# A change to a kernel

A Trainium2 kernel in raw Bass. Each change is traced through the code before it is run; then its result is given, and at the end why.

## The inputs

From the reference program:

~~~python
D_MODEL = 1024
BATCH = 1
SEQ = 128
DEPTH = 1
DEC_BATCH = 1
DEC_SEQ = 512
PAST_LEN = 256
GRID_W = 64
GLA_HEADS = 4
GLA_DK = 64
GLA_DV = 128
GLA_QK = GLA_HEADS * GLA_DK
GLA_V = GLA_HEADS * GLA_DV
GLA_LOWRANK = 16
GLA_GATE_NORM = 16.0
GLA_CHUNK = 64
NA_HEADS = 8
NA_HD = 64
NA_W = NA_HEADS * NA_HD
NA_WIN_ROWS = 8
NA_WIN_COLS = 16
D_FF = 2816
CONV_W = 3
EPS = 1e-6
Q_BLOCK = 128
IN_SIZES = (GLA_QK, GLA_QK, GLA_V, GLA_V, GLA_LOWRANK, GLA_LOWRANK, NA_W, NA_W, NA_W, D_MODEL, D_MODEL)
D_IN = sum(IN_SIZES)
kernel_name = 'hybrid_gla_natten_prefix_dit_step'
_drawn_inputs = setup_inputs
def setup_inputs(seed: int = 0) -> dict:
    key = jax.random.key(seed)
    ks = jax.random.split(key, 28)
    nrm = lambda kk, shape, s=1.0: jax.random.normal(kk, shape, jnp.float32) * s
    gain = lambda kk, shape: 1.0 + 0.02 * jax.random.normal(kk, shape, jnp.float32)
    L = DEPTH
    return {
        'x_prompt': nrm(ks[0], (BATCH, SEQ, D_MODEL)),
        'x_sample': nrm(ks[1], (DEC_BATCH, DEC_SEQ, D_MODEL)),
        'c': nrm(ks[2], (DEC_BATCH, D_MODEL)),
        'cache_na_k': nrm(ks[3], (DEC_BATCH, L, PAST_LEN, NA_HEADS, NA_HD)),
        'cache_na_v': nrm(ks[4], (DEC_BATCH, L, PAST_LEN, NA_HEADS, NA_HD)),
        'state_gla_fwd': nrm(ks[5], (DEC_BATCH, L, GLA_HEADS, GLA_DK, GLA_DV), 2.0),
        'state_gla_bwd': nrm(ks[6], (DEC_BATCH, L, GLA_HEADS, GLA_DK, GLA_DV), 2.0),
        'c_ctx': nrm(ks[7], (D_MODEL,)),
        'w_ada': nrm(ks[8], (L, D_MODEL, 6 * D_MODEL), 0.3 * D_MODEL ** -0.5),
        'b_ada': nrm(ks[9], (L, 6 * D_MODEL), 0.02),
        'g_norm_mix': gain(ks[10], (L, D_MODEL)),
        'w_in': nrm(ks[11], (L, D_MODEL, D_IN), D_MODEL ** -0.5),
        'w_alpha_fwd': nrm(ks[12], (L, GLA_LOWRANK, GLA_QK), GLA_LOWRANK ** -0.5),
        'b_alpha_fwd': nrm(ks[13], (L, GLA_QK), 0.1),
        'w_alpha_bwd': nrm(ks[14], (L, GLA_LOWRANK, GLA_QK), GLA_LOWRANK ** -0.5),
        'b_alpha_bwd': nrm(ks[15], (L, GLA_QK), 0.1),
        'g_gla_norm': gain(ks[16], (L, GLA_DV)),
        'g_q_norm': gain(ks[17], (L, NA_HD)),
        'g_k_norm': gain(ks[18], (L, NA_HD)),
        'rpb': nrm(ks[19], (L, NA_HEADS, 2 * NA_WIN_ROWS - 1, 2 * NA_WIN_COLS - 1), 0.1),
        'w_gla_o': nrm(ks[20], (L, GLA_V, D_MODEL), GLA_V ** -0.5),
        'w_na_o': nrm(ks[21], (L, NA_W, D_MODEL), NA_W ** -0.5),
        'w_out': nrm(ks[22], (L, D_MODEL, D_MODEL), D_MODEL ** -0.5),
        'g_norm_ffn': gain(ks[23], (L, D_MODEL)),
        'w_up': nrm(ks[24], (L, D_MODEL, 2 * D_FF), D_MODEL ** -0.5),
        'w_conv': nrm(ks[25], (L, CONV_W, 2 * D_FF), CONV_W ** -0.5),
        'b_conv': nrm(ks[26], (L, 2 * D_FF), 0.02),
        'w_down': nrm(ks[27], (L, D_FF, D_MODEL), D_FF ** -0.5),
    }
def setup_inputs(seed=0):
    import zlib
    import numpy as np
    out = dict(_drawn_inputs(seed))
    spreads = {}
    factors = {'cache_na_k': 8.0,
     'cache_na_v': 7.984,
     'state_gla_fwd': 8.0,
     'state_gla_bwd': 8.0,
     'g_gla_norm': 37.787,
     'g_q_norm': 8.0,
     'g_k_norm': 8.049,
     'rpb': 8.0,
     'w_na_o': 2.776,
     'g_norm_ffn': 8.0,
     'b_conv': 8.0}
    for name, (base, spread) in spreads.items():
        noise = np.random.default_rng([zlib.crc32(name.encode()), seed]).standard_normal(out[name].shape)
        drawn = base * np.exp(spread * noise) if base else spread * noise
        out[name] = __import__('jax').numpy.asarray(drawn.astype(out[name].dtype))
    for name, factor in factors.items():
        out[name] = (out[name] * factor).astype(out[name].dtype)
    return out
~~~

## The kernel

This version passes the check below. Parts that the changes do not touch are left out, as marked.

~~~python
from contextlib import ExitStack
import concourse.bass as bass
from concourse import mybir
P = 128
F32 = mybir.dt.float32
F32R = mybir.dt.float32r
U8 = mybir.dt.uint8
I32 = mybir.dt.int32
ACT = mybir.ActivationFunctionType
ALU = mybir.AluOpType
AX = mybir.AxisListType
D = 1024
NK = D // P
SAMPLE, CONTEXT = 512, 128
TOK = SAMPLE + CONTEXT
NT = TOK // P
HALF = TOK // 2
BANK = 512
PAST = 256
GH, DK, DV = 4, 64, 128
NH, HD = 8, 64
GRID_W, ROWS = 64, 8
GC = 16
WR, WC = 8, 16
D_FF = 2816
NF = D_FF // P
EPS = 1e-6
MASKED = -8e30
IN_Z = 1536
IN_NA, IN_MGLA, IN_MNA = 1568, 3104, 4128
C_Z = 0
C_GLA = 1
C_NA = C_GLA + 12
C_MG = C_NA + 12
C_POST = C_MG + 8
C_OUT = C_POST + 16
C_UP = C_OUT + 8
C_DOWN = C_UP + 2 * NF
DOWN_K = [8, 7, 7]
ADA_FIRST = 16
ADA_SLOTS = 6
ADA_HI = 4
ADA_LAG = 2
ADA_REST = 48 - ADA_FIRST
# ... lines 45 to 47 left out
KEYS = [(0, 2, 384), (0, 3, 0), (1, 3, 0), (2, 2, 640)]
N_LEVEL = 8
def hybrid_dit_step(nc, x_prompt, x_sample, c, cache_k, cache_v, state_f, state_b, c_ctx, w_ada, b_ada,
# ... lines 51 to 53 left out
    with ExitStack() as ctx:
        base = 16512
        def at(name, offset, shape, dt=F32):
            return nc.alloc_sbuf_tensor_at(name, [P] + list(shape), dt, offset=base + offset)
        def sem(name):
            return ctx.enter_context(nc.semaphore(name))
        ident = at("ident", 0, [P])
# ... lines 61 to 63 left out
        mod = at("mod", 3072, [48, 2])
        a1 = at("a1", 3456, [NK, 2])
        a2 = at("a2", 3456, [NK, 2])
# ... lines 67 to 70 left out
        RAW = 3712
# ... lines 72 to 74 left out
        H = RAW + 24576
        h_hi = at("h_hi", H, [NK, TOK], F32R)
        h_lo = at("h_lo", H + 20480, [NK, TOK], F32R)
        R = H + 40960
# ... lines 79 to 83 left out
        xT = at("xT", R + 107616, [NK, TOK])
        x_sq = at("x_sq", R + 87136, [2, TOK])
        rstd = at("rstd", R + 92256, [TOK])
        h_t = at("h_t", R + 94816, [TOK])
        h_f = at("h_f", R + 97376, [2, TOK])
        cond_sig = at("cond_sig", R + 102496, [2 * NK])
        cond = at("cond", R + 102560, [2, NK])
        rpb_rows = at("rpb_rows", R + 0, [NH, ROWS, 31])
# ... lines 92 to 105 left out
        Y = at("Y", R + 87040, [4, NT, P + 1])
        U = at("U", R + 97376, [12, TOK])
        A = at("A", R + 107616, [2, NT, 2, P])
        kt = at("kt", R + 97376, [2, NT, 256])
        S = at("S", R + 87040, [2, 4, 2, DV])
# ... lines 111 to 125 left out
        bias = at("bias", R + 88064, [2, 896])
# ... lines 127 to 146 left out
        zeros = at("zeros", R + 67584, [HALF])
        x2 = at("x2", R + 123008, [NK, TOK])
        rstd2 = at("rstd2", R + 0, [TOK])
        h2_t = at("h2_t", R + 2560, [TOK])
        h2_f = at("h2_f", R + 5120, [2, TOK])
        ua = at("ua", R + 0, [TOK + 3])
        ug = at("ug", R + 2592, [TOK + 3])
        ca = at("ca", R + 5184, [TOK + 1])
# ... lines 155 to 157 left out
        yT = at("yT", R + 0, [2, TOK])
        y_tok = at("y_tok", R + 5120, [2, NT, P])
        PJ = ctx.enter_context(nc.psum_tensor("PJ", [P, 4 * BANK], F32))
        PA = ctx.enter_context(nc.psum_tensor("PA", [P, 4 * BANK], F32))
        def halves(ps, pair):
            return ps[:, pair * 2 * BANK:(pair + 1) * 2 * BANK].rearrange("p (b n) -> p b n", b=2)[:, :, 0:HALF]
        def by_half(t):
            return t.rearrange("p (b n) -> p b n", b=2)
# ... lines 166 to 173 left out
        hi_done, lo_done, slot_freed = sem("hi_done"), sem("lo_done"), sem("slot_freed")
# ... lines 175 to 177 left out
        xt_ps, xt_cp, xt_sq, xt_st = sem("xt_ps"), sem("xt_cp"), sem("xt_sq"), sem("xt_st")
        kct_ps, kct_cp = sem("kct_ps"), sem("kct_cp")
        rows_set, mod_ps, mod_set, a1_set = sem("rows_set"), sem("mod_ps"), sem("mod_set"), sem("a1_set")
        rs_ln, rs_done = sem("rs_ln"), sem("rs_done")
        ht_set, hf_set, hhi_set, hlo_set = sem("ht_set"), sem("hf_set"), sem("hhi_set"), sem("hlo_set")
        bias8_set = sem("bias8_set")
        tile_ready, tile_freed = sem("tile_ready"), sem("tile_freed")
        la_ps, la_abs, la_exp, la_ln, la_min, la_sub, la_sum = (sem(n) for n in (
# ... lines 186 to 207 left out
        xc_in = [sem("xc_in0"), sem("xc_in1")]
        out_ps, xc_ps, xc_cp, x2_set, x2_sqd, x2_st, zero_set = (sem(n) for n in (
            "out_ps", "xc_ps", "xc_cp", "x2_set", "x2_sqd", "x2_st", "zero_set"))
        rs2_ln, rs2_done, h2t_set, h2f_set, h2hi_set, h2lo_set, pad_set = (sem(n) for n in (
            "rs2_ln", "rs2_done", "h2t_set", "h2f_set", "h2hi_set", "h2lo_set", "pad_set"))
        up_ps, ua_set, ug_set, ca_step, cg_step, silu_set, prod_set, acthi_set, actlo_set = (sem(n) for n in (
            "up_ps", "ua_set", "ug_set", "ca_step", "cg_step", "silu_set", "prod_set", "acthi_set", "actlo_set"))
        dn_ps, y_set, yt_ps, y_cp, y_stored = (sem(n) for n in ("dn_ps", "y_set", "yt_ps", "y_cp", "y_stored"))
        w_in_v = w_in[0].rearrange("(k p) n -> p k n", p=P)
        w_ada_v = w_ada[0].rearrange("(k p) n -> p k n", p=P)
        w_go_v = w_gla_o[0].rearrange("(k p) n -> p k n", p=P)
# ... lines 219 to 223 left out
        ys_v = y_sample[0].rearrange("(t p) d -> p t d", p=P)
# ... lines 225 to 227 left out
            def chunk(slot, n, src, col, free, k=8, src2=None):
                if free is not None:
                    sp.wait_ge(lo_done, free)
                    sp.sem_inc(slot_freed, 1)
                if src2 is None:
                    sp.dma_start(wraw[:, slot, 0:4, :], src[:, n:n + 4, bass.ds(col, P)]).then_inc(raw_in[slot], 16)
                    sp.dma_start(wraw[:, slot, 4:k, :], src[:, n + 4:n + k, bass.ds(col, P)]).then_inc(raw_in[slot], 16)
                else:
                    sp.dma_start(wraw[:, slot, 0:4, :], src[:, 0:4, bass.ds(col, P)]).then_inc(raw_in[slot], 16)
                    sp.dma_start(wraw[:, slot, 4:8, :], src2[:, 0:4, bass.ds(col, P)]).then_inc(raw_in[slot], 16)
            def ada_piece(at_, q):
                return w_ada_v[:, 2 * q:2 * q + 2, at_:at_ + 4 * P] if isinstance(at_, int) else \
                    w_ada_v[:, 2 * q:2 * q + 2, bass.ds(at_, 4 * P)]
# ... lines 241 to 262 left out
            def ada_rest_piece(a, at_):
                sp.dma_start(ada_rest[:, a, :, :], ada_piece(at_, a)).then_inc(ada2_in[a], 16)
# ... lines 265 to 296 left out
            def lo(slot, ready, k=8):
                pool.wait_ge(hi_done, ready)
                pool.tensor_tensor(wlo[:, slot, 0:k, :], wraw[:, slot, 0:k, :],
                                   whi[:, slot, 0:k, :].bitcast(F32), ALU.subtract).then_inc(lo_done, 1)
# ... lines 301 to 349 left out
        def _(pe):
            def project(slot, ready, hi, lo, ps, pair, k0=0, k1=8, w0=0, start=True, stop=True, done=None):
                if ready is not None:
                    pe.wait_ge(lo_done, ready)
                for k in range(k0, k1):
                    for b in range(2):
                        out = ps[:, (2 * pair + b) * BANK:(2 * pair + b) * BANK + HALF]
                        tok = slice(b * HALF, (b + 1) * HALF)
                        pe.matmul(out, whi[:, slot, w0 + k, :], hi(k)[:, tok], start=start and k == k0, stop=False)
                        pe.matmul(out, whi[:, slot, w0 + k, :], lo(k)[:, tok], start=False, stop=False)
                    for b in range(2):
                        out = ps[:, (2 * pair + b) * BANK:(2 * pair + b) * BANK + HALF]
                        tok = slice(b * HALF, (b + 1) * HALF)
                        mm = pe.matmul(out, wlo[:, slot, w0 + k, :], hi(k)[:, tok], start=False, stop=stop and k == k1 - 1)
                if done is not None:
                    mm.then_inc(done, 1)
# ... lines 366 to 372 left out
            def x_stats(f):
                pe.wait_ge(xt_sq, f + 1)
                for b in range(2):
                    mm = pe.matmul(PJ[:, b * BANK:b * BANK + HALF], ones[:, :], x_sq[:, f % 2, b * HALF:(b + 1) * HALF],
                                   start=f == 0, stop=f == NK - 1)
                mm.then_inc(xt_st, 1)
            def modulation(out, w_hi, w_lo, q):
                for k in range(2):
                    pe.matmul(out, cond4[:, 2 * q + k, :], w_hi[:, k, :], start=q == 0 and k == 0, stop=False)
                    mm = pe.matmul(out, cond4[:, 2 * q + k, :], w_lo[:, k, :], start=False, stop=q == 3 and k == 1)
                return mm
            for f in range(NK + ADA_LAG):
                if f < NK:
                    if f == 1:
                        pe.wait_ge(cvec_done, 1)
                    if f >= 2:
                        pe.wait_ge(xt_cp, f - 1)
                    for t in range(NT):
                        tr = pe.transpose(PA[:, (f % 2) * 1024 + t * P:(f % 2) * 1024 + (t + 1) * P],
                                          x_rows[:, t, f * P:(f + 1) * P], ident[:, :])
                    tr.then_inc(xt_ps, 1)
                if 1 <= f <= NK:
                    x_stats(f - 1)
                if f >= ADA_LAG:
                    if f == ADA_LAG:
                        pe.wait_ge(cond_done, 3)
                    for a in (2 * (f - ADA_LAG), 2 * (f - ADA_LAG) + 1):
                        pe.wait_ge(ada_lod, a + 1)
                        if a % 4 == 0 and a >= 8:
                            pe.wait_ge(rows_set, a // 4 - 1)
# ... lines 403 to 440 left out
            def next_bank():
                n = bank_seq[0]
                bank_seq[0] += 1
                if n >= 4:
                    pe.wait_ge(lv_cp, n - 3)
                return (n % 4) * BANK
            def v_rows():
                pe.wait_ge(tile_freed, 9)
                pe.wait_ge(la_abs, 4)
                pe.wait_ge(la_min, 4)
                for t in range(NT):
                    at_ = next_bank()
                    for f in range(4):
                        tr = pe.transpose(PA[:, at_ + f * P:at_ + (f + 1) * P], U[:, 4 + f, t * P:(t + 1) * P], ident[:, :])
                    tr.then_inc(vt_ps, 1)
            def level(n):
                w = n % 2
                pe.wait_ge(lv_set, n + 1)
                for r in range(2):
                    for t0 in (0, 2, 4):
                        at_ = next_bank()
                        for t in range(t0, min(t0 + 2, NT)):
                            for dt in range(2):
                                o = at_ + ((t - t0) * 2 + dt) * P
                                mm = pe.matmul(PA[:, o:o + P], lvl[64 * r:64 * r + 64, w, 2 + dt, t * P:(t + 1) * P],
                                               lvl[64 * r:64 * r + 64, w, dt, t * P:(t + 1) * P], start=True, stop=True)
                        mm.then_inc(lv_ps, 1)
            def key_rows():
                for d in range(2):
                    pe.wait_ge(lv_set, N_LEVEL + d + 1)
                    for t0 in (0, 2, 4):
                        at_ = next_bank()
                        for t in range(t0, min(t0 + 2, NT)):
                            for dt in range(2):
                                o = at_ + ((t - t0) * 2 + dt) * P
                                tr = pe.transpose(PA[:, o:o + P], lvl[:, d, 2 + dt, t * P:(t + 1) * P], ident[:, :])
                        tr.then_inc(kt_ps, 1)
# ... lines 478 to 612 left out
            def rest(j, pieces_):
                for a in pieces_:
                    pe.wait_ge(ada2_lod, j * 4 + (a + 1))
                    modulation(PA[0:4, 1024:1536], ada_rest_hi[:, a % 2], ada_rest_lo[:, a], a).then_inc(ada2_used, 1)
# ... lines 617 to 630 left out
                mm.then_inc(ada2_ps, 1)
            pe.wait_ge(mixlo_set, NK)
            pe.wait_ge(ada2_cp, NK)
            pe.wait_ge(zero_set, 2)
            for b in range(2):
                pe.matmul(PA[:, (2 + b) * BANK:(2 + b) * BANK + HALF], ones[:, :], zeros[:, :], start=True, stop=False)
            def x2_stats(slot, stop):
                for b in range(2):
                    mm = pe.matmul(PA[:, (2 + b) * BANK:(2 + b) * BANK + HALF], ones[:, :],
                                   x2_sq[:, slot, b * HALF:(b + 1) * HALF], start=False, stop=stop)
                mm.then_inc(x2_st, 1)
            mh = lambda k: mix_hi[:, k, :]
            ml = lambda k: mix_lo[:, k, :]
            with pe.Fori(0, 4) as i:
                for b in range(2):
                    if b == 0:
                        pe.wait_ge(x2_set, i * 2)
                    project((b + 1) % 2, i * 2 + (C_OUT + b + 1), mh, ml, PJ, b, done=out_ps)
                    pe.wait_ge(xc_in[b], i * 32 + 32)
                    pe.wait_ge(xc_cp, i * 2 + b)
# ... lines 651 to 654 left out
                    x2_stats((b + 1) % 2, False)
            pe.wait_ge(x2_sqd, NK)
            x2_stats(1, True)
            pe.wait_ge(h2lo_set, NK)
            with pe.Fori(0, NF) as j:
                pe.wait_ge(ua_set, j)
                project(1, j * 2 + (C_UP + 1), hh, hl, PJ, 0, done=up_ps)
                pe.wait_ge(ug_set, j)
                project(0, j * 2 + (C_UP + 2), hh, hl, PJ, 1, done=up_ps)
            pe.wait_ge(actlo_set, NF)
            with pe.Fori(0, 4) as i:
                for b in range(2):
                    pe.wait_ge(y_set, i * 2)
                    k0 = 0
                    for q in range(3):
                        n = 3 * b + q
                        project((n + 1) % 2, i * 6 + (C_DOWN + n + 1), lambda k, k0=k0: act_hi[:, k0 + k, :],
                                lambda k, k0=k0: act_lo[:, k0 + k, :], PJ, b, k1=DOWN_K[q],
                                start=q == 0, stop=q == 2, done=dn_ps)
                        k0 += DOWN_K[q]
                        if n == 3:
                            pe.wait_ge(y_set, i * 2 + 1)
                            pe.wait_ge(y_cp, i * 2)
                            for t in range(NT):
                                tr = pe.transpose(PA[:, t * P:(t + 1) * P], yT[:, 0, t * P:(t + 1) * P], ident[:, :])
                            tr.then_inc(yt_ps, 1)
                pe.wait_ge(y_set, i * 2 + 2)
                for t in range(NT):
                    tr = pe.transpose(PA[:, 1024 + t * P:1024 + (t + 1) * P], yT[:, 1, t * P:(t + 1) * P], ident[:, :])
                tr.then_inc(yt_ps, 1)
        def level_view(x, w):
            return lvl[:, x[0], 2 * x[1]:2 * x[1] + 2, :].rearrange("p d (t a b c) -> p (d t a) b c", t=NT, b=2, c=w)
        def y_view(d):
            return Y[:, 2 * d:2 * d + 2, :, :].rearrange("p d t n -> p (d t) n")
        @block.scalar
        def _(act):
            def on_constant():
                act.wait_ge(const_set, 4)
            def hi(slot, loaded):
                act.wait_ge(raw_in[slot], loaded * 32)
                act.activation(whi[:, slot, :, :], wraw[:, slot, :, :], ACT.Copy).then_inc(hi_done, 1)
            conv = w_conv[0].rearrange("t (r n) -> t r n", n=P)
            act.dma_start(vec_rows[V_C:V_C + 8, 1, :], c[0].rearrange("(r n) -> r n", n=P)).then_inc(cvec_in, 16)
            act.dma_start(vec_rows[V_CCTX:V_CCTX + 8, 1, :], c_ctx.rearrange("(r n) -> r n", n=P)).then_inc(cvec_in, 16)
            act.dma_start(pick[0:4, :], tables[0:4, 1280:1282]).then_inc(tab_in, 16)
# ... lines 700 to 707 left out
            act.activation(cond_sig[:, :], vec[:, 1, V_C:V_C + 16], ACT.Sigmoid).then_inc(cond_sg, 1)
            act.wait_ge(const_set, 4)
            for f in range(NK + ADA_LAG):
                if f < NK:
                    act.wait_ge(xt_cp, f + 1)
                    if f >= 2:
                        act.wait_ge(xt_st, f - 1)
                    act.activation(x_sq[:, f % 2, :], xT[:, f, :], ACT.Square).then_inc(xt_sq, 1)
                if f >= ADA_LAG:
                    for a in (2 * (f - ADA_LAG), 2 * (f - ADA_LAG) + 1):
                        act.wait_ge(ada_in[a % ADA_SLOTS], 16 * (a // ADA_SLOTS + 1))
                        if a >= ADA_HI:
                            act.wait_ge(ada_used, a - ADA_HI + 1)
                        act.activation(ada_hi[:, a % ADA_HI], ada_first[:, a % ADA_SLOTS], ACT.Copy).then_inc(ada_hid, 1)
            act.wait_ge(xt_st, NK)
            act.activation(by_half(rstd[:, :]), halves(PJ, 0), ACT.Ln, bias=eps[:, :], scale=1.0 / D).then_inc(rs_ln, 1)
            act.wait_ge(rs_ln, 1)
            act.activation(rstd[:, :], rstd[:, :], ACT.Exp, scale=-0.5).then_inc(rs_done, 1)
            act.wait_ge(kct_ps, 1)
            act.activation(kcT[:, :, :].rearrange("p a b -> p (a b)"), PA[:, 0:1024], ACT.Copy).then_inc(kct_cp, 1)
            act.wait_ge(rpb_moved, 16 * GC)
            act.dma_start(window[:, :], tables[:, 384:384 + 896]).then_inc(mask_in, 16)
            act.dma_start(level_mask[:, :, :].bitcast(I32), level_masks).then_inc(mask_in, 16)
            hi(0, 1)
            for k in range(NK):
                act.wait_ge(hf_set, k + 1)
                act.activation(h_hi[:, k, :], h_f[:, k % 2, :], ACT.Copy).then_inc(hhi_set, 1)
            hi(1, 1)
            act.wait_ge(bias8_set, 1)
            act.wait_ge(tile_ready, 1)
# ... lines 738 to 790 left out
            def gla_square(hd):
                act.activation(og_sq[:, hd % 2, :], oT[:, hd, :], ACT.Square).then_inc(og_sqd, 1)
# ... lines 793 to 854 left out
            def rest_hi(j, a):
                act.wait_ge(ada2_in[a], j * 16 + 16)
                act.wait_ge(ada2_used, j * 4 + max(a - 1, 0))
                act.activation(ada_rest_hi[:, a % 2], ada_rest[:, a], ACT.Copy).then_inc(ada2_hid, 1)
# ... lines 859 to 872 left out
            with act.Fori(0, 4) as i:
                for b in range(2):
                    act.wait_ge(out_ps, i * 2 + (b + 1))
                    hi((b + 1) % 2, i + (26 + b))
                    on_constant()
                    act.wait_ge(xc_ps, i * 2 + (b + 1))
                    act.activation(x2[:, bass.ds(i * 2 + b, 1), :], PA[:, 0:TOK].unsqueeze(1), ACT.Copy).then_inc(xc_cp, 1)
                    on_constant()
                    act.wait_ge(x2_set, i * 2 + (b + 1))
                    act.wait_ge(x2_st, i * 2 + b)
                    act.activation(x2_sq[:, b:b + 1, :], x2[:, bass.ds(i * 2 + b, 1), :], ACT.Square).then_inc(x2_sqd, 1)
            act.wait_ge(x2_st, NK + 1)
            act.activation(by_half(rstd2[:, :]), halves(PA, 1), ACT.Ln, bias=eps[:, :], scale=1.0 / D).then_inc(rs2_ln, 1)
            act.wait_ge(rs2_ln, 1)
            act.activation(rstd2[:, :], rstd2[:, :], ACT.Exp, scale=-0.5).then_inc(rs2_done, 1)
            for k in range(NK):
                act.wait_ge(h2f_set, k + 1)
                act.activation(h_hi[:, k, :], h2_f[:, k % 2, :], ACT.Copy).then_inc(h2hi_set, 1)
            act.wait_ge(pad_set, 2)
            with act.Fori(0, NF) as j:
                for b, (u, step, done) in enumerate(((ua, ca_step, ua_set), (ug, cg_step, ug_set))):
# ... lines 894 to 904 left out
                act.activation(act_hi[:, bass.ds(j, 1), 0:SAMPLE], ca[:, 0:SAMPLE].unsqueeze(1), ACT.Copy)
                act.activation(act_hi[:, bass.ds(j, 1), SAMPLE:TOK], ca[:, SAMPLE + 1:TOK + 1].unsqueeze(1), ACT.Copy)\
                   .then_inc(acthi_set, 1)
            def down(i, last):
                for n in range(6):
                    act.wait_ge(dn_ps, i * 6 + (n + 1))
                    if not (last and n >= 4):
                        hi((n + 1) % 2, i * 3 + ((C_DOWN + 2 + n) // 2 + 1))
                    if n in (3, 5):
                        b = 0 if n == 3 else 1
                        act.wait_ge(yt_ps, i * 2 + (b + 1))
                        act.wait_ge(y_stored, i * 64)
                        act.activation(y_tok[:, b, :, :].rearrange("p t n -> p (t n)"), PA[:, b * 1024:b * 1024 + TOK],
                                       ACT.Copy).then_inc(y_cp, 1)
                        act.wait_ge(y_cp, i * 2 + (b + 1))
                        act.dma_start(ys_v[:, :, bass.ds(i * 256 + b * P, P)], y_tok[:, b, 0:4, :]).then_inc(y_stored, 16)
                        act.dma_start(y_prompt[0][:, bass.ds(i * 256 + b * P, P)], y_tok[:, b, 4, :]).then_inc(y_stored, 16)
            with act.Fori(0, 3) as i:
                down(i, False)
            down(3, True)
            act.wait_ge(y_stored, 16 * 16)
            act.wait_ge(ko_stored, 4 * 16)
            act.wait_ge(s_stored, 2 * 16)
            act.wait_ge(nv_stored, 16)
        @block.vector
        def _(dve):
            def bc(ap, shape):
                return ap.to_broadcast(shape)
            def on_constant():
                dve.wait_ge(const_set, 4)
# ... lines 935 to 949 left out
            def rows_out(g):
                dve.wait_ge(ada_used, 4 * g + 4)
                dve.tensor_copy(mod_rows[0:4, g, :], PJ[0:4, (2 + g % 2) * BANK:(3 + g % 2) * BANK]).then_inc(rows_set, 1)
            for f in range(NK + ADA_LAG):
# ... lines 954 to 956 left out
                if f >= ADA_LAG:
                    for a in (2 * (f - ADA_LAG), 2 * (f - ADA_LAG) + 1):
                        dve.wait_ge(ada_hid, a + 1)
                        dve.tensor_tensor(ada_lo[:, a % ADA_SLOTS], ada_first[:, a % ADA_SLOTS],
                                          ada_hi[:, a % ADA_HI].bitcast(F32), ALU.subtract).then_inc(ada_lod, 1)
                    if f - ADA_LAG >= 2 and (f - ADA_LAG) % 2 == 0:
                        rows_out((f - ADA_LAG) // 2 - 1)
            rows_out(3)
            dve.wait_ge(vec_ps, 3)
            dve.tensor_copy(vec[:, 0, 0:ROWS_0], PA[:, 1024:1024 + ROWS_0])
# ... lines 967 to 974 left out
            dve.wait_ge(a1_set, 1)
            dve.tensor_tensor(a1[:, :, :], a1[:, :, :], bc(vec[:, 0, V_GMIX:V_GMIX + NK].unsqueeze(2), [P, NK, 2]),
                              ALU.mult).then_inc(a1_set, 1)
            def modulated(src, rs, t, f, sc_, sh, t_set, f_set, hi_set, lo_set):
                def low(k):
                    dve.wait_ge(hi_set, k + 1)
                    dve.tensor_tensor(h_lo[:, k, :], f[:, k % 2, :], h_hi[:, k, :].bitcast(F32), ALU.subtract)\
                       .then_inc(lo_set, 1)
                for k in range(NK):
                    if k >= 1:
                        dve.wait_ge(f_set, k)
                    dve.tensor_tensor(t[:, :], src[:, k, :], rs[:, :], ALU.mult).then_inc(t_set, 1)
                    dve.wait_ge(t_set, k + 1)
                    if k >= 2:
                        dve.wait_ge(lo_set, k - 1)
                    dve.tensor_scalar(f[:, k % 2, 0:SAMPLE], t[:, 0:SAMPLE], sc_[:, k, 0:1], sh(k, 0), ALU.mult, ALU.add)
                    dve.tensor_scalar(f[:, k % 2, SAMPLE:TOK], t[:, SAMPLE:TOK], sc_[:, k, 1:2], sh(k, 1), ALU.mult, ALU.add)\
                       .then_inc(f_set, 1)
                    if k >= 1:
                        low(k - 1)
                low(NK - 1)
            dve.wait_ge(a1_set, 2)
            dve.wait_ge(rs_done, 1)
            modulated(xT, rstd, h_t, h_f, a1, lambda k, r: mod[:, k, r:r + 1], ht_set, hf_set, hhi_set, hlo_set)
            dve.memset(Y[:, :, :, 0:1], 0.0).then_inc(const_set, 1)
            for m in range(4):
                dve.wait_ge(la_abs, m + 1)
# ... lines 1002 to 1019 left out
            def copied(ins):
                ins.then_inc(lv_cp, 1)
                bank_seq[0] += 1
            def bank():
                return (bank_seq[0] % 4) * BANK
# ... lines 1025 to 1033 left out
                    def tokens(y, first):
                        return y[:, :, first:first + P].rearrange("p m (a b c) -> p m a b c", b=2, c=w)[:, :, :, 0, :]
                    def border(y):
                        v = y[:, :, w:w + P - w + 1:2 * w] if pairs > 1 else y[:, :, w:w + 1]
                        return v.unsqueeze(3).to_broadcast(sh)
                    q = lvl[:, b, 0:2, :].rearrange("p d (t a b c) -> p (d t) a b c", t=NT, b=2, c=w)
                    k = lvl[:, b, 2:4, :].rearrange("p d (t a b c) -> p (d t) a b c", t=NT, b=2, c=w)
                    def later(y, first):
                        if pairs == 1:
                            return y[:, :, first:first + w].unsqueeze(2)
                        return y[:, :, first - w:first - w + P].rearrange("p m (a b c) -> p m a b c", b=2, c=w)[:, :, :, 1, :]
# ... lines 1045 to 1058 left out
            def decayed(n):
                dve.wait_ge(lv_exp, n)
                dve.tensor_tensor(lvl[:, n % 2, :, :], lvl[:, n % 2, :, :], U[:, 0:4, :], ALU.mult).then_inc(lv_set, 1)
            def score_copy(n):
                for r in range(2):
                    for g, t0 in enumerate((0, 2, 4)):
                        nt = min(2, NT - t0)
                        dve.wait_ge(lv_ps, 6 * n + 3 * r + g + 1)
                        copied(dve.copy_predicated(
                            A[:, r, t0:t0 + nt, :, :].rearrange("p t d n -> p (t d) n"),
                            bc(level_mask[:, n, :].unsqueeze(1), [P, 2 * nt, P]),
                            PA[:, bank():bank() + nt * 256].rearrange("p (m n) -> p m n", n=P)))
# ... lines 1071 to 1107 left out
            def gla_low(hd):
                dve.wait_ge(og_hid, hd + 1)
                dve.tensor_tensor(og_lo[:, hd, :], oT[:, hd, :], og_hi[:, hd, :].bitcast(F32), ALU.subtract)\
                   .then_inc(og_lod, 1)
# ... lines 1112 to 1194 left out
            dve.tensor_tensor(a2[:, :, :], a2[:, :, :], bc(vec[:, 0, V_GFFN:V_GFFN + NK].unsqueeze(2), [P, NK, 2]),
                              ALU.mult).then_inc(mod_all, 1)
            dve.wait_ge(mod_all, 2)
            dve.memset(zeros[:, :], 0.0).then_inc(zero_set, 1)
            dve.memset(x2_sq[:, 1, :], 0.0).then_inc(zero_set, 1)
            def pieces(pair):
                o = pair * 2 * BANK
                return ((slice(0, HALF), PJ[:, o:o + HALF], 0),
                        (slice(HALF, SAMPLE), PJ[:, o + BANK:o + BANK + SAMPLE - HALF], 0),
                        (slice(SAMPLE, TOK), PJ[:, o + BANK + SAMPLE - HALF:o + BANK + HALF], 1))
            with dve.Fori(0, 4) as i:
                for b in range(2):
                    dve.wait_ge(xc_cp, i * 2 + (b + 1))
                    dve.wait_ge(out_ps, i * 2 + (b + 1))
                    for cols, ps, req in pieces(b):
                        x_ = x2[:, bass.ds(i * 2 + b, 1), cols]
                        ins = dve.scalar_tensor_tensor(
                            out=x_, in0=ps.unsqueeze(1),
                            scalar=mod[:, bass.ds(i * 2 + (2 * NK + b), 1), req:req + 1].rearrange("p a b -> p (a b)"),
                            in1=x_, op0=ALU.mult, op1=ALU.add)
                    ins.then_inc(x2_set, 1)
            dve.wait_ge(rs2_done, 1)
            modulated(x2, rstd2, h2_t, h2_f, a2, lambda k, r: mod[:, 3 * NK + k, r:r + 1], h2t_set, h2f_set, h2hi_set, h2lo_set)
            dve.wait_ge(h2lo_set, NK)
            dve.memset(ua[:, :], 0.0).then_inc(pad_set, 1)
            dve.memset(ug[:, :], 0.0).then_inc(pad_set, 1)
            n = TOK + 1
            def tap(s, col):
                return vec[:, s, bass.ds(col, 1)]
# ... lines 1224 to 1255 left out
_INS = ["x_prompt", "x_sample", "c", "cache_na_k", "cache_na_v", "state_gla_fwd", "state_gla_bwd", "c_ctx", "w_ada",
        "b_ada", "g_norm_mix", "w_in", "w_alpha_fwd", "b_alpha_fwd", "w_alpha_bwd", "b_alpha_bwd", "g_gla_norm",
        "g_q_norm", "g_k_norm", "rpb", "w_gla_o", "w_na_o", "w_out", "g_norm_ffn", "w_up", "w_conv", "b_conv", "w_down"]
_OUTS = [(1, CONTEXT, D), (1, SAMPLE, D), (1, 1, CONTEXT, NH, HD), (1, 1, CONTEXT, NH, HD),
# ... lines 1260 to 1268 left out
    col = p % GC
    for at_, first, group, offsets in ((384, 1, None, (-1, 0, 1)), (768, 0, 0, (0, 1)), (1024, 3, 3, (-1, 0))):
# ... lines 1271 to 1282 left out
def kernel(**inputs):
# ... lines 1284 to 1289 left out
    def add(name, a):
        arrays[f"in_{name}_dram"] = a
        args.append(nc.dram_tensor(f"in_{name}_dram", a.shape, _mybir.dt.from_np(a.dtype), kind="ExternalInput").ap())
# ... lines 1293 to 1296 left out
    for i, shape in enumerate(_OUTS):
        args.append(nc.dram_tensor(f"out_{i}_dram", shape, F32, kind="ExternalOutput").ap())
# ... lines 1299 to 1302 left out
~~~

## The check

Each version is built for the chip and then run in the instruction-level simulator with its race detector on. The run must end, and the outputs must be finite and agree with the reference within bounds. A version can fail by a data race, a semaphore race, a deadlock, NaN or inf, wrong values, a read of memory that it has not written, or a refusal by the build. The simulator fills memory that was never written with NaN and refuses most reads of bytes that still belong to an earlier tile. The race detector takes semaphore waits and drains, with what follows from them, as order. Queue order serves between TensorE's matmuls and transposes, except in the row-tile case below; on another engine it does not order a compute instruction's write after an earlier compute instruction's read, whatever the distance. It also counts as data races, when nothing orders them, two engines on one PSUM bank and 32-partition quadrant, reads included; two matmuls from different row tiles of one tiling mode into one bank and quadrant; and two Pool instructions in which different Q7 cores both read or both write the same 16 partitions, the cores being counted from each operand's start partition. A wait on an engine's compute instruction covers its earlier compute instructions. Most reads of SBUF or PSUM bytes last written under another tensor's name are refused, padding included.

## Change 1, to the kernel above

~~~diff
--- before.py
+++ after.py
@@ -84,8 +84,7 @@
         xT = at("xT", R + 107616, [NK, TOK])
         x_sq = at("x_sq", R + 87136, [2, TOK])
         rstd = at("rstd", R + 92256, [TOK])
-        h_t = at("h_t", R + 94816, [TOK])
-        h_f = at("h_f", R + 97376, [2, TOK])
+        h_t = at("h_t", R + 94816, [2, TOK])
         cond_sig = at("cond_sig", R + 102496, [2 * NK])
         cond = at("cond", R + 102560, [2, NK])
         rpb_rows = at("rpb_rows", R + 0, [NH, ROWS, 31])
@@ -147,8 +146,7 @@
         zeros = at("zeros", R + 67584, [HALF])
         x2 = at("x2", R + 123008, [NK, TOK])
         rstd2 = at("rstd2", R + 0, [TOK])
-        h2_t = at("h2_t", R + 2560, [TOK])
-        h2_f = at("h2_f", R + 5120, [2, TOK])
+        h2_t = at("h2_t", R + 2560, [2, TOK])
         ua = at("ua", R + 0, [TOK + 3])
         ug = at("ug", R + 2592, [TOK + 3])
         ca = at("ca", R + 5184, [TOK + 1])
@@ -179,7 +177,7 @@
         kct_ps, kct_cp = sem("kct_ps"), sem("kct_cp")
         rows_set, mod_ps, mod_set, a1_set = sem("rows_set"), sem("mod_ps"), sem("mod_set"), sem("a1_set")
         rs_ln, rs_done = sem("rs_ln"), sem("rs_done")
-        ht_set, hf_set, hhi_set, hlo_set = sem("ht_set"), sem("hf_set"), sem("hhi_set"), sem("hlo_set")
+        ht_set, hhi_set, hlo_set = sem("ht_set"), sem("hhi_set"), sem("hlo_set")
         bias8_set = sem("bias8_set")
         tile_ready, tile_freed = sem("tile_ready"), sem("tile_freed")
         la_ps, la_abs, la_exp, la_ln, la_min, la_sub, la_sum = (sem(n) for n in (
@@ -208,11 +206,12 @@
         xc_in = [sem("xc_in0"), sem("xc_in1")]
         out_ps, xc_ps, xc_cp, x2_set, x2_sqd, x2_st, zero_set = (sem(n) for n in (
             "out_ps", "xc_ps", "xc_cp", "x2_set", "x2_sqd", "x2_st", "zero_set"))
-        rs2_ln, rs2_done, h2t_set, h2f_set, h2hi_set, h2lo_set, pad_set = (sem(n) for n in (
-            "rs2_ln", "rs2_done", "h2t_set", "h2f_set", "h2hi_set", "h2lo_set", "pad_set"))
+        rs2_ln, rs2_done, h2t_set, h2hi_set, h2lo_set, pad_set = (sem(n) for n in (
+            "rs2_ln", "rs2_done", "h2t_set", "h2hi_set", "h2lo_set", "pad_set"))
         up_ps, ua_set, ug_set, ca_step, cg_step, silu_set, prod_set, acthi_set, actlo_set = (sem(n) for n in (
             "up_ps", "ua_set", "ug_set", "ca_step", "cg_step", "silu_set", "prod_set", "acthi_set", "actlo_set"))
-        dn_ps, y_set, yt_ps, y_cp, y_stored = (sem(n) for n in ("dn_ps", "y_set", "yt_ps", "y_cp", "y_stored"))
+        dn_ps, y_set, yt_ps, y_cp = (sem(n) for n in ("dn_ps", "y_set", "yt_ps", "y_cp"))
+        y_stored = [sem("y_stored0"), sem("y_stored1")]
         w_in_v = w_in[0].rearrange("(k p) n -> p k n", p=P)
         w_ada_v = w_ada[0].rearrange("(k p) n -> p k n", p=P)
         w_go_v = w_gla_o[0].rearrange("(k p) n -> p k n", p=P)
@@ -381,7 +380,7 @@
                     pe.matmul(out, cond4[:, 2 * q + k, :], w_hi[:, k, :], start=q == 0 and k == 0, stop=False)
                     mm = pe.matmul(out, cond4[:, 2 * q + k, :], w_lo[:, k, :], start=False, stop=q == 3 and k == 1)
                 return mm
-            for f in range(NK + ADA_LAG):
+            for f in range(NK + ADA_LAG + 1):
                 if f < NK:
                     if f == 1:
                         pe.wait_ge(cvec_done, 1)
@@ -393,10 +392,10 @@
                     tr.then_inc(xt_ps, 1)
                 if 1 <= f <= NK:
                     x_stats(f - 1)
-                if f >= ADA_LAG:
-                    if f == ADA_LAG:
+                if f > ADA_LAG:
+                    if f == ADA_LAG + 1:
                         pe.wait_ge(cond_done, 3)
-                    for a in (2 * (f - ADA_LAG), 2 * (f - ADA_LAG) + 1):
+                    for a in (2 * (f - ADA_LAG) - 2, 2 * (f - ADA_LAG) - 1):
                         pe.wait_ge(ada_lod, a + 1)
                         if a % 4 == 0 and a >= 8:
                             pe.wait_ge(rows_set, a // 4 - 1)
@@ -643,8 +642,6 @@
             ml = lambda k: mix_lo[:, k, :]
             with pe.Fori(0, 4) as i:
                 for b in range(2):
-                    if b == 0:
-                        pe.wait_ge(x2_set, i * 2)
                     project((b + 1) % 2, i * 2 + (C_OUT + b + 1), mh, ml, PJ, b, done=out_ps)
                     pe.wait_ge(xc_in[b], i * 32 + 32)
                     pe.wait_ge(xc_cp, i * 2 + b)
@@ -655,33 +652,49 @@
                     x2_stats((b + 1) % 2, False)
             pe.wait_ge(x2_sqd, NK)
             x2_stats(1, True)
-            pe.wait_ge(h2lo_set, NK)
-            with pe.Fori(0, NF) as j:
-                pe.wait_ge(ua_set, j)
-                project(1, j * 2 + (C_UP + 1), hh, hl, PJ, 0, done=up_ps)
-                pe.wait_ge(ug_set, j)
-                project(0, j * 2 + (C_UP + 2), hh, hl, PJ, 1, done=up_ps)
-            pe.wait_ge(actlo_set, NF)
-            with pe.Fori(0, 4) as i:
-                for b in range(2):
-                    pe.wait_ge(y_set, i * 2)
+            pe.wait_ge(x2_set, NK)
+            pe.wait_ge(lo_done, C_UP + 2)
+            for k in range(NK):
+                pe.wait_ge(h2lo_set, k + 1)
+                for b in range(2):
+                    project((b + 1) % 2, None, hh, hl, PJ, b, k0=k, k1=k + 1, start=k == 0, stop=k == NK - 1,
+                            done=up_ps if k == NK - 1 else None)
+            with pe.Fori(0, NF - 1) as j:
+                pe.wait_ge(ua_set, j + 1)
+                project(1, j * 2 + (C_UP + 3), hh, hl, PJ, 0, done=up_ps)
+                pe.wait_ge(ug_set, j + 1)
+                project(0, j * 2 + (C_UP + 4), hh, hl, PJ, 1, done=up_ps)
+            def out_rows(b, done, copied):
+                pe.wait_ge(y_set, done)
+                if copied is not None:
+                    pe.wait_ge(y_cp, copied)
+                for t in range(NT):
+                    tr = pe.transpose(PA[:, b * 1024 + t * P:b * 1024 + (t + 1) * P], yT[:, b, t * P:(t + 1) * P], ident[:, :])
+                tr.then_inc(yt_ps, 1)
+            def down_step(i, first):
+                for b in range(2):
                     k0 = 0
+                    if not first:
+                        pe.wait_ge(y_set, i * 2 + (b - 1))
                     for q in range(3):
                         n = 3 * b + q
+                        if q == 2:
+                            pe.wait_ge(actlo_set, NF)
                         project((n + 1) % 2, i * 6 + (C_DOWN + n + 1), lambda k, k0=k0: act_hi[:, k0 + k, :],
                                 lambda k, k0=k0: act_lo[:, k0 + k, :], PJ, b, k1=DOWN_K[q],
                                 start=q == 0, stop=q == 2, done=dn_ps)
                         k0 += DOWN_K[q]
                         if n == 3:
-                            pe.wait_ge(y_set, i * 2 + 1)
-                            pe.wait_ge(y_cp, i * 2)
-                            for t in range(NT):
-                                tr = pe.transpose(PA[:, t * P:(t + 1) * P], yT[:, 0, t * P:(t + 1) * P], ident[:, :])
-                            tr.then_inc(yt_ps, 1)
-                pe.wait_ge(y_set, i * 2 + 2)
-                for t in range(NT):
-                    tr = pe.transpose(PA[:, 1024 + t * P:1024 + (t + 1) * P], yT[:, 1, t * P:(t + 1) * P], ident[:, :])
-                tr.then_inc(yt_ps, 1)
+                            out_rows(0, i * 2 + 1, None if first else i * 2 - 1)
+                        if n == 0 and not first:
+                            out_rows(1, i * 2, i * 2 - 2)
+            pe.wait_ge(ua_set, NF)
+            pe.wait_ge(ug_set, NF)
+            pe.wait_ge(actlo_set, NF - 1)
+            down_step(0, True)
+            with pe.Fori(0, 3) as i:
+                down_step(i + 1, False)
+            out_rows(1, 8, 6)
         def level_view(x, w):
             return lvl[:, x[0], 2 * x[1]:2 * x[1] + 2, :].rearrange("p d (t a b c) -> p (d t a) b c", t=NT, b=2, c=w)
         def y_view(d):
@@ -693,6 +706,10 @@
             def hi(slot, loaded):
                 act.wait_ge(raw_in[slot], loaded * 32)
                 act.activation(whi[:, slot, :, :], wraw[:, slot, :, :], ACT.Copy).then_inc(hi_done, 1)
+            def shifted(k, t_set, t, shift, hi_set):
+                act.wait_ge(t_set, k + 1)
+                act.activation(h_hi[:, k, 0:SAMPLE], t[:, k % 2, 0:SAMPLE], ACT.Identity, bias=shift[:, 0:1])
+                act.activation(h_hi[:, k, SAMPLE:TOK], t[:, k % 2, SAMPLE:TOK], ACT.Identity, bias=shift[:, 1:2]).then_inc(hi_set, 1)
             conv = w_conv[0].rearrange("t (r n) -> t r n", n=P)
             act.dma_start(vec_rows[V_C:V_C + 8, 1, :], c[0].rearrange("(r n) -> r n", n=P)).then_inc(cvec_in, 16)
             act.dma_start(vec_rows[V_CCTX:V_CCTX + 8, 1, :], c_ctx.rearrange("(r n) -> r n", n=P)).then_inc(cvec_in, 16)
@@ -708,17 +725,17 @@
             act.activation(cond_sig[:, :], vec[:, 1, V_C:V_C + 16], ACT.Sigmoid).then_inc(cond_sg, 1)
             act.wait_ge(const_set, 4)
             for f in range(NK + ADA_LAG):
-                if f < NK:
-                    act.wait_ge(xt_cp, f + 1)
-                    if f >= 2:
-                        act.wait_ge(xt_st, f - 1)
-                    act.activation(x_sq[:, f % 2, :], xT[:, f, :], ACT.Square).then_inc(xt_sq, 1)
                 if f >= ADA_LAG:
                     for a in (2 * (f - ADA_LAG), 2 * (f - ADA_LAG) + 1):
                         act.wait_ge(ada_in[a % ADA_SLOTS], 16 * (a // ADA_SLOTS + 1))
                         if a >= ADA_HI:
                             act.wait_ge(ada_used, a - ADA_HI + 1)
                         act.activation(ada_hi[:, a % ADA_HI], ada_first[:, a % ADA_SLOTS], ACT.Copy).then_inc(ada_hid, 1)
+                if f < NK:
+                    act.wait_ge(xt_cp, f + 1)
+                    if f >= 2:
+                        act.wait_ge(xt_st, f - 1)
+                    act.activation(x_sq[:, f % 2, :], xT[:, f, :], ACT.Square).then_inc(xt_sq, 1)
             act.wait_ge(xt_st, NK)
             act.activation(by_half(rstd[:, :]), halves(PJ, 0), ACT.Ln, bias=eps[:, :], scale=1.0 / D).then_inc(rs_ln, 1)
             act.wait_ge(rs_ln, 1)
@@ -730,8 +747,7 @@
             act.dma_start(level_mask[:, :, :].bitcast(I32), level_masks).then_inc(mask_in, 16)
             hi(0, 1)
             for k in range(NK):
-                act.wait_ge(hf_set, k + 1)
-                act.activation(h_hi[:, k, :], h_f[:, k % 2, :], ACT.Copy).then_inc(hhi_set, 1)
+                shifted(k, ht_set, h_t, mod[:, k, :], hhi_set)
             hi(1, 1)
             act.wait_ge(bias8_set, 1)
             act.wait_ge(tile_ready, 1)
@@ -886,8 +902,7 @@
             act.wait_ge(rs2_ln, 1)
             act.activation(rstd2[:, :], rstd2[:, :], ACT.Exp, scale=-0.5).then_inc(rs2_done, 1)
             for k in range(NK):
-                act.wait_ge(h2f_set, k + 1)
-                act.activation(h_hi[:, k, :], h2_f[:, k % 2, :], ACT.Copy).then_inc(h2hi_set, 1)
+                shifted(k, h2t_set, h2_t, mod[:, 3 * NK + k, :], h2hi_set)
             act.wait_ge(pad_set, 2)
             with act.Fori(0, NF) as j:
                 for b, (u, step, done) in enumerate(((ua, ca_step, ua_set), (ug, cg_step, ug_set))):
@@ -905,24 +920,34 @@
                 act.activation(act_hi[:, bass.ds(j, 1), 0:SAMPLE], ca[:, 0:SAMPLE].unsqueeze(1), ACT.Copy)
                 act.activation(act_hi[:, bass.ds(j, 1), SAMPLE:TOK], ca[:, SAMPLE + 1:TOK + 1].unsqueeze(1), ACT.Copy)\
                    .then_inc(acthi_set, 1)
-            def down(i, last):
+            def rows_out(b, n, stored):
+                act.wait_ge(yt_ps, n)
+                if stored is not None:
+                    act.wait_ge(y_stored[b], stored)
+                act.activation(y_tok[:, b, :, :].rearrange("p t n -> p (t n)"), PA[:, b * 1024:b * 1024 + TOK],
+                               ACT.Copy).then_inc(y_cp, 1)
+                act.wait_ge(y_cp, n)
+                col = (n - 1) * P
+                act.dma_start(ys_v[:, :, cols(col)], y_tok[:, b, 0:4, :]).then_inc(y_stored[b], 16)
+                act.dma_start(y_prompt[0][:, cols(col)], y_tok[:, b, 4, :]).then_inc(y_stored[b], 16)
+            def cols(col):
+                return slice(col, col + P) if isinstance(col, int) else bass.ds(col, P)
+            def down(i, first, last):
                 for n in range(6):
                     act.wait_ge(dn_ps, i * 6 + (n + 1))
                     if not (last and n >= 4):
                         hi((n + 1) % 2, i * 3 + ((C_DOWN + 2 + n) // 2 + 1))
-                    if n in (3, 5):
-                        b = 0 if n == 3 else 1
-                        act.wait_ge(yt_ps, i * 2 + (b + 1))
-                        act.wait_ge(y_stored, i * 64)
-                        act.activation(y_tok[:, b, :, :].rearrange("p t n -> p (t n)"), PA[:, b * 1024:b * 1024 + TOK],
-                                       ACT.Copy).then_inc(y_cp, 1)
-                        act.wait_ge(y_cp, i * 2 + (b + 1))
-                        act.dma_start(ys_v[:, :, bass.ds(i * 256 + b * P, P)], y_tok[:, b, 0:4, :]).then_inc(y_stored, 16)
-                        act.dma_start(y_prompt[0][:, bass.ds(i * 256 + b * P, P)], y_tok[:, b, 4, :]).then_inc(y_stored, 16)
-            with act.Fori(0, 3) as i:
-                down(i, False)
-            down(3, True)
-            act.wait_ge(y_stored, 16 * 16)
+                    if n == 0 and not first:
+                        rows_out(1, i * 2, i * 32 - 32)
+                    if n == 3:
+                        rows_out(0, i * 2 + 1, None if first else i * 32)
+            down(0, True, False)
+            with act.Fori(0, 2) as i:
+                down(i + 1, False, False)
+            down(3, False, True)
+            rows_out(1, 8, 96)
+            for b in range(2):
+                act.wait_ge(y_stored[b], 4 * 32)
             act.wait_ge(ko_stored, 4 * 16)
             act.wait_ge(s_stored, 2 * 16)
             act.wait_ge(nv_stored, 16)
@@ -959,8 +984,8 @@
                         dve.wait_ge(ada_hid, a + 1)
                         dve.tensor_tensor(ada_lo[:, a % ADA_SLOTS], ada_first[:, a % ADA_SLOTS],
                                           ada_hi[:, a % ADA_HI].bitcast(F32), ALU.subtract).then_inc(ada_lod, 1)
-                    if f - ADA_LAG >= 2 and (f - ADA_LAG) % 2 == 0:
-                        rows_out((f - ADA_LAG) // 2 - 1)
+                    if f - ADA_LAG >= 3 and (f - ADA_LAG) % 2 == 1:
+                        rows_out((f - ADA_LAG - 3) // 2)
             rows_out(3)
             dve.wait_ge(vec_ps, 3)
             dve.tensor_copy(vec[:, 0, 0:ROWS_0], PA[:, 1024:1024 + ROWS_0])
@@ -975,27 +1000,27 @@
             dve.wait_ge(a1_set, 1)
             dve.tensor_tensor(a1[:, :, :], a1[:, :, :], bc(vec[:, 0, V_GMIX:V_GMIX + NK].unsqueeze(2), [P, NK, 2]),
                               ALU.mult).then_inc(a1_set, 1)
-            def modulated(src, rs, t, f, sc_, sh, t_set, f_set, hi_set, lo_set):
+            def modulated(src, rs, t, sc_, sh, t_set, hi_set, lo_set):
                 def low(k):
                     dve.wait_ge(hi_set, k + 1)
-                    dve.tensor_tensor(h_lo[:, k, :], f[:, k % 2, :], h_hi[:, k, :].bitcast(F32), ALU.subtract)\
-                       .then_inc(lo_set, 1)
+                    for r, cols in enumerate((slice(0, SAMPLE), slice(SAMPLE, TOK))):
+                        ins = dve.scalar_tensor_tensor(out=h_lo[:, k, cols], in0=t[:, k % 2, cols], scalar=sh(k, r),
+                                                       in1=h_hi[:, k, cols].bitcast(F32), op0=ALU.add, op1=ALU.subtract)
+                    ins.then_inc(lo_set, 1)
                 for k in range(NK):
-                    if k >= 1:
-                        dve.wait_ge(f_set, k)
-                    dve.tensor_tensor(t[:, :], src[:, k, :], rs[:, :], ALU.mult).then_inc(t_set, 1)
-                    dve.wait_ge(t_set, k + 1)
                     if k >= 2:
                         dve.wait_ge(lo_set, k - 1)
-                    dve.tensor_scalar(f[:, k % 2, 0:SAMPLE], t[:, 0:SAMPLE], sc_[:, k, 0:1], sh(k, 0), ALU.mult, ALU.add)
-                    dve.tensor_scalar(f[:, k % 2, SAMPLE:TOK], t[:, SAMPLE:TOK], sc_[:, k, 1:2], sh(k, 1), ALU.mult, ALU.add)\
-                       .then_inc(f_set, 1)
+                    for r, cols in enumerate((slice(0, SAMPLE), slice(SAMPLE, TOK))):
+                        ins = dve.scalar_tensor_tensor(out=t[:, k % 2, cols], in0=src[:, k, cols], scalar=sc_[:, k, r:r + 1],
+                                                       in1=rs[:, cols], op0=ALU.mult, op1=ALU.mult)
+                    ins.then_inc(t_set, 1)
                     if k >= 1:
                         low(k - 1)
                 low(NK - 1)
             dve.wait_ge(a1_set, 2)
             dve.wait_ge(rs_done, 1)
-            modulated(xT, rstd, h_t, h_f, a1, lambda k, r: mod[:, k, r:r + 1], ht_set, hf_set, hhi_set, hlo_set)
+            modulated(xT, rstd, h_t, a1, lambda k, r: mod[:, k, r:r + 1], ht_set, hhi_set, hlo_set)
+            dve.wait_ge(hlo_set, NK)
             dve.memset(Y[:, :, :, 0:1], 0.0).then_inc(const_set, 1)
             for m in range(4):
                 dve.wait_ge(la_abs, m + 1)
@@ -1214,7 +1239,7 @@
                             in1=x_, op0=ALU.mult, op1=ALU.add)
                     ins.then_inc(x2_set, 1)
             dve.wait_ge(rs2_done, 1)
-            modulated(x2, rstd2, h2_t, h2_f, a2, lambda k, r: mod[:, 3 * NK + k, r:r + 1], h2t_set, h2f_set, h2hi_set, h2lo_set)
+            modulated(x2, rstd2, h2_t, a2, lambda k, r: mod[:, 3 * NK + k, r:r + 1], h2t_set, h2hi_set, h2lo_set)
             dve.wait_ge(h2lo_set, NK)
             dve.memset(ua[:, :], 0.0).then_inc(pad_set, 1)
             dve.memset(ug[:, :], 0.0).then_inc(pad_set, 1)
~~~

### Trace

1. Hunks in order.
 - `h_t` and `h2_t` become `[2, TOK]` (5120 bytes). `h_f`, `h2_f` and their semaphores go.
 - `y_stored` becomes a pair.
 - The PE ada loop runs one trip more, with `a` shifted back one trip.
 - The `x2_set` wait leaves the output-projection loop.
 - The first up pair is peeled and interleaved over k. The up Fori is `NF - 1`.
 - The down loop is peeled, with `out_rows` moved.
 - ACT gets `shifted`, reading `mod`. Its ada block goes ahead of the square.
 - ACT `down` gets `rows_out`.
 - DVE `rows_out` moves to odd trips. `modulated` is rewritten. A `hlo_set` wait precedes the Y memset.

2. Space. `h_t` covers R+94816 to R+99936, inside the old `h_t` plus `h_f`. `h2_t` covers R+2560 to R+7680, inside the old pair. Nothing grows.

3. `modulated` at k=0: DVE writes `t[:,0]` in two halves, and the second raises `t_set` to 1. ACT waits `t_set` k+1 and writes both halves of `h_hi`, then raises `hi_set`. `low(0)` waits `hi_set` 1, so the DVE read of its own `t` is ordered through ACT. Is slot 0 overwritten early at k=2? `wait_ge(lo_set, k - 1)` is 1, so `low(0)` has ended, and it had itself waited for ACT's read. At k=7 the wait is 6, which covers `low(5)`, the earlier user of slot 1. The reuse is ordered.

4. Arithmetic and operands. t is `(src*sc)*rs`; `hi` is the rounded `t+shift`; `lo` is `(t+shift) - hi`. This is the old formula with another association. The bias `mod[:, k, :][:, 0:1]` is `[P,1]` in SBUF, as is the DVE scalar. ACT's affine step and the DVE ALU are both fp32 by the Trainium skill, so the split holds to rounding.

5. Is `mod` ready for ACT? ACT waits `t_set`, raised by DVE after `a1_set` 2. In phase two `h2t_set` follows `mod_all` 2 on DVE. The writing lines of `mod` are left out, but DVE's previous version read the same shift columns at this place, and a wait on DVE covers its predecessors. ACT therefore inherits that order.

6. Overlays. Y is 4*5*129*4 = 10320 bytes from R+87040 to R+97360, over `rstd` and `h_t` slot 0. Could the memset hit a pending read? The new `dve.wait_ge(hlo_set, NK)` covers every `low` and, through `hi_set`, every ACT read. U starts at R+97376, over slot 1; its values come from projections that need all eight `h_lo`, so after `low(7)`. `ua` and `ug` cover `h2_t` and are cleared after `wait_ge(h2lo_set, NK)`.

7. Ada loop. PE f=3 takes a=0,1; f=6 takes 6,7; f=10 takes 14,15. Could ACT and PE wait in a ring? ACT trip f wants `ada_used` up to 2f-6, ending with PE trip f-1. PE trip f-1 wants `xt_sq` f-1 (ACT trip f-2) and `ada_lod` 2f-6 (DVE trip f-2). ACT then waits `xt_cp` f+1, which DVE raises ahead of its own ada work. DVE trip 5 runs `rows_out(0)`, wanting `ada_used` 4 from PE trip 4; trip 7 wants 8 from PE trip 6; trip 9 wants 12 from PE trip 8. PE wants `rows_set` 1 at trip 7 (DVE trip 5) and 2 at trip 9 (DVE trip 7). Every edge points backwards, and the final `rows_out(3)` gets 16 from PE trip 10.

8. Ada buffers. `ada_hi` slot a%4 is rewritten after `ada_used` a-3, so use a-4 is over. `ada_lo` slot a%6 is rewritten after `ada_hid` a+1, which implies the same. Row banks PJ 2 and 3 alternate: a=8 waits `rows_set` 1, a=12 waits 2. The bank DVE reads is not the one PE writes. The modulation call itself is left out (403 on).

9. Removed `x2_set` wait. Step s = 2i+b writes PJ pair b. DVE's reads of that pair at step s-2 end at `x2_set` s-1. What orders them? At step s-1 PE calls `x2_stats` on the slot ACT squared at s-2. `x2_stats` holds no wait, so the `x2_sqd` wait must stand in left-out lines 651 to 654, and slot data from step s-2 needs `x2_sqd` s-1. ACT's square follows `wait_ge(x2_set, ...)` of the same count. PE therefore holds `x2_set` s-1 before step s. The removed wait was redundant under that inference.

10. Peeled up pair. C_UP is 57, odd, so slot 1 holds chunk 57 and slot 0 chunk 58; `lo_done` 59 covers both. ACT's out loop prepares chunks 51 to 58, so the wait can be met. `project(... k0=k, k1=k+1)` starts only at k=0 and stops only at k=7. The four accumulations use four separate banks, so no `first_mm` clears another. `x2_set` NK frees both pairs; `h2lo_set` k+1 covers both operands. `up_ps` rises first for slot 1, then slot 0, the order ACT consumes. Fori j=0 wants 60 and 61, j=20 wants 100 and 101: chunks 59 through 100. `ua_set` j+1 is the old value for real trip j+1.

11. Down on PE. The first trip waits `ua_set` and `ug_set` NF, so PJ is read out. `actlo_set` 21 covers k 0 to 14; q=2 (k 15 to 21) waits 22. Later trips: b=0 waits `y_set` 2i-1, b=1 waits 2i, each the last read of its pair. `out_rows(0, 2i+1, 2i-1)` follows ACT's copy of the previous b=0 rows; `out_rows(1, 2i, 2i-2)` follows the previous b=1 copy; the tail uses 8 and 6.

12. yT overlays `ua` and `ug`, and PE no longer waits `actlo_set` NF first. DVE's yT lines are left out; its first y needs the finished sum, `dn_ps` 3, after `actlo_set` NF. Reuse: yT[1] of trip i-1 is transposed after n=0 of trip i, ahead of `dn_ps` 6i+6; yT[0] likewise ahead of 6i+3. A `yt_ps` wait on DVE would see the same count sequence.

13. Ring among ACT, PE and DVE. At n=0 of trip i ACT runs `hi` first, then waits `yt_ps` 2i. PE reaches that after project n=0, needing y_set 2i (from `dn_ps` 6i) and y_cp 2i-2. Chunk n=1 was prepared at n=5 earlier. No edge returns to ACT's blocked point.

14. `y_tok` and stores. Each use adds 32 to its own semaphore. b=0 at trip i waits 32i, b=1 waits 32i-32, the tail 96; the end waits 128 each. Columns: n=1 gives 0, n=2 gives 128, n=7 gives 768, n=8 gives 896. `cols` is defined before the first call of `rows_out`. `y_cp` n equals the copy count. `y_tok` over `ca` is written after `yt_ps` 1, hence after `actlo_set` NF.

15. Weighing: no fault was found. The riskiest access is the PJ write after the removed wait, closed by ACT's `act.wait_ge(x2_set, i * 2 + (b + 1))` ahead of `x2_sqd`, with one PE line unseen. Next is the Y memset, closed by `hlo_set` NK. The forecast is that this version passes.

Verdict before the run: it passes the check (chance of passing: 86 in 100).

### Result

The version passed the check.

## Why change 1 passed

A near version failed with a semaphore race:

~~~text
SemaphoreRace: Activation (I-4398) waits for semaphore $253 y_stored >= 32, which can be met by Activation (I-4323) (incremented it to 16), Activation (I-4324) (incremented it to 32) and also by Activation (I-4367) (incremented it to 48), Activation (I-4368) (incremented it to 64): on hardware the wait may pass after either.
~~~

From that version to this one (the hunks that bear on the fault; 5 others are left out):

~~~diff
--- before.py
+++ after.py
@@ -211,5 +211,6 @@
         up_ps, ua_set, ug_set, ca_step, cg_step, silu_set, prod_set, acthi_set, actlo_set = (sem(n) for n in (
             "up_ps", "ua_set", "ug_set", "ca_step", "cg_step", "silu_set", "prod_set", "acthi_set", "actlo_set"))
-        dn_ps, y_set, yt_ps, y_cp, y_stored = (sem(n) for n in ("dn_ps", "y_set", "yt_ps", "y_cp", "y_stored"))
+        dn_ps, y_set, yt_ps, y_cp = (sem(n) for n in ("dn_ps", "y_set", "yt_ps", "y_cp"))
+        y_stored = [sem("y_stored0"), sem("y_stored1")]
         w_in_v = w_in[0].rearrange("(k p) n -> p k n", p=P)
         w_ada_v = w_ada[0].rearrange("(k p) n -> p k n", p=P)
@@ -925,11 +924,11 @@
                 act.wait_ge(yt_ps, n)
                 if stored is not None:
-                    act.wait_ge(y_stored, stored)
+                    act.wait_ge(y_stored[b], stored)
                 act.activation(y_tok[:, b, :, :].rearrange("p t n -> p (t n)"), PA[:, b * 1024:b * 1024 + TOK],
                                ACT.Copy).then_inc(y_cp, 1)
                 act.wait_ge(y_cp, n)
                 col = (n - 1) * P
-                act.dma_start(ys_v[:, :, cols(col)], y_tok[:, b, 0:4, :]).then_inc(y_stored, 16)
-                act.dma_start(y_prompt[0][:, cols(col)], y_tok[:, b, 4, :]).then_inc(y_stored, 16)
+                act.dma_start(ys_v[:, :, cols(col)], y_tok[:, b, 0:4, :]).then_inc(y_stored[b], 16)
+                act.dma_start(y_prompt[0][:, cols(col)], y_tok[:, b, 4, :]).then_inc(y_stored[b], 16)
             def cols(col):
                 return slice(col, col + P) if isinstance(col, int) else bass.ds(col, P)
@@ -940,13 +939,14 @@
                         hi((n + 1) % 2, i * 3 + ((C_DOWN + 2 + n) // 2 + 1))
                     if n == 0 and not first:
-                        rows_out(1, i * 2, i * 64 - 64)
+                        rows_out(1, i * 2, i * 32 - 32)
                     if n == 3:
-                        rows_out(0, i * 2 + 1, None if first else i * 64 - 32)
+                        rows_out(0, i * 2 + 1, None if first else i * 32)
             down(0, True, False)
             with act.Fori(0, 2) as i:
                 down(i + 1, False, False)
             down(3, False, True)
-            rows_out(1, 8, 192)
-            act.wait_ge(y_stored, 16 * 16)
+            rows_out(1, 8, 96)
+            for b in range(2):
+                act.wait_ge(y_stored[b], 4 * 32)
             act.wait_ge(ko_stored, 4 * 16)
             act.wait_ge(s_stored, 2 * 16)
~~~

The easiest place to break was reuse of `y_tok`, whose two halves can have stores in flight together, before the change as well as after it. Each `rows_out` starts two stores, +16 each. This version gives each half its own count: `act.wait_ge(y_stored[b], stored)`. At trip i the b=0 wait is 32i, and exactly i earlier uses of that half have added 32i. The b=1 wait inside trip i is 32i-32, the tail is 96, and the end is 128. Every wait therefore asks for all the increments issued so far on its semaphore.

The near version shared one `y_stored`. At trip 1, `rows_out(1, i * 2, i * 64 - 64)` issued stores raising the count to 48 and 64. Then `rows_out(0, i * 2 + 1, None if first else i * 64 - 32)` waited for 32, meant for the first half's stores. I-4398 is that wait, the only one on `y_stored` that asks for 32: I-4367 and I-4368 could fill it in place of I-4323 and I-4324, freeing `y_tok` half 0 early.

The message states the rule. The Trainium skill's DMA page agrees: two DMAs in flight on one semaphore can meet a wait early, so a semaphore belongs to each slot. The kernel before the change also shared one, but its b=0 wait `i * 64` asked for everything issued; the b=1 wait repeated a count already reached.

On a chip. No chip run of this version is shown, and a pass in the simulator leaves that open.

The trace in hindsight. The forecast was right. Step 14 decided it: "Each use adds 32 to its own semaphore", with 32i, 32i-32, 96 and 128, all correct on recount.

Step 6 is false in "`ua` and `ug` cover `h2_t`": `ug` ends at R+5164, while `h2_t` runs to R+7680, and `ca` from R+5184 lies over nearly all of the remainder. `ca` is computed from up projections that need `h2lo_set` NK, so the order holds.

Steps 5, 7, 9 and 12 rested partly on left-out lines: the writes of `mod`, the `xt_cp` increment, the `x2_sqd` wait on PE, and the yT code. The pass settles those doubts for the simulator only.

To carry over. When stores of two buffer halves can be in flight together, check at each reuse wait that every increment issued so far on that semaphore is either counted by the wait or ordered after the increments that it counts; otherwise the other half's stores can meet it, and a semaphore for each half is one cure.
